# A change to a kernel

A Trainium2 kernel in Tile for eight cores. Each change is traced through the code before it is run; then its result is given, and at the end why.

## The inputs

From the reference program:

~~~python
D_MODEL = 2048
BATCH = 1
SEQ = 512
DEPTH = 1
CHUNK = 64
LEFT_CHUNKS = 8
BAND = LEFT_CHUNKS + 1
MIX_WIDTH = D_MODEL
ATTN_WIDTH = MIX_WIDTH // 2
POOL_WIDTH = MIX_WIDTH - ATTN_WIDTH
HEAD_DIM = 128
N_HEADS = ATTN_WIDTH // HEAD_DIM
REL_CLIP = 128
POOL_WINDOWS = (2, 4, 8, 16)
N_POOL_GROUPS = len(POOL_WINDOWS)
POOL_GROUP = POOL_WIDTH // N_POOL_GROUPS
IN_WIDTH = 3 * ATTN_WIDTH + POOL_WIDTH
D_FF = 5632
CONV_WIDTH = 3
NORM_EPS = 1e-6
kernel_name = "hybrid_chunked_attn_multiscale_pool_convffn"
_drawn_inputs = setup_float32
def setup_float32(seed: int = 0) -> dict:
    key = jax.random.key(0)
    ks = jax.random.split(key, 16)
    f32 = jnp.float32
    nrm = lambda k, shape, s: jax.random.normal(k, shape, f32) * s
    gain = lambda k, n: 1.0 + 0.02 * jax.random.normal(k, (DEPTH, n), f32)
    return {
        "x": nrm(ks[0], (BATCH, SEQ, D_MODEL), 1.0),
        "pre_mix_g": gain(ks[1], D_MODEL),
        "w_in": nrm(ks[2], (DEPTH, D_MODEL, IN_WIDTH), D_MODEL ** -0.5),
        "rel_bias": nrm(ks[3], (DEPTH, N_HEADS, 2 * REL_CLIP + 1), 0.1),
        "pool_w": nrm(ks[4], (DEPTH, N_POOL_GROUPS, POOL_GROUP, POOL_GROUP), POOL_GROUP ** -0.5),
        "pool_scale": gain(ks[5], POOL_WIDTH),
        "w_o": nrm(ks[6], (DEPTH, MIX_WIDTH, D_MODEL), MIX_WIDTH ** -0.5),
        "post_mix_g": gain(ks[7], D_MODEL),
        "pre_ffn_g": gain(ks[8], D_MODEL),
        "w_up": nrm(ks[9], (DEPTH, D_MODEL, 2 * D_FF), D_MODEL ** -0.5),
        "conv_w": nrm(ks[10], (DEPTH, CONV_WIDTH, 2 * D_FF), CONV_WIDTH ** -0.5),
        "conv_b": nrm(ks[11], (DEPTH, 2 * D_FF), 0.01),
        "w_down": nrm(ks[12], (DEPTH, D_FF, D_MODEL), D_FF ** -0.5),
        "post_ffn_g": gain(ks[13], D_MODEL),
    }
def setup_float32(seed=0):
    import zlib
    import numpy as np
    out = dict(_drawn_inputs(seed))
    spreads = {}
    factors = {'pre_mix_g': 3.249,
     'rel_bias': 5.425,
     'pool_scale': 3.342,
     'post_mix_g': 3.428,
     'pre_ffn_g': 3.434,
     'conv_b': 6.831,
     'post_ffn_g': 4.813}
    for name, (base, spread) in spreads.items():
        noise = np.random.default_rng([zlib.crc32(name.encode()), seed]).standard_normal(out[name].shape)
        drawn = base * np.exp(spread * noise) if base else spread * noise
        out[name] = __import__('jax').numpy.asarray(drawn.astype(out[name].dtype))
    for name, factor in factors.items():
        out[name] = (out[name] * factor).astype(out[name].dtype)
    return out
def setup_inputs():
    return {k: jnp.asarray(v).astype(jnp.bfloat16) for k, v in setup_float32(0).items()}
~~~

## The kernel

This version passes the check below.

~~~python
import concourse.bass as bass
from concourse import mybir
from concourse.masks import make_identity
AF = mybir.ActivationFunctionType
OP = mybir.AluOpType
BF = mybir.dt.bfloat16
F32 = mybir.dt.float32
I32 = mybir.dt.int32
AX = mybir.AxisListType.X
GROUPS = [list(range(8))]
NT = 4
T = 128
D = 2048
FF = 5632
FC = 704
EPS = 1e-6
def input_shard_spec():
    c8 = ("core_a", "core_b", "hbm")
    return {
        "rel_bias": (None, c8, None),
        "w_o": (None, None, c8),
        "w_down": (None, None, c8),
        "post_mix_g": (None, c8),
        "pre_ffn_g": (None, c8),
        "post_ffn_g": (None, c8),
    }
def kernel(tc, ins, outs):
    nc = tc.nc
    out = outs[0]
    x = ins["x"]
    from contextlib import ExitStack
    with ExitStack() as es:
        cst = es.enter_context(tc.sbuf_pool(name="cst", bufs=1))
        wk = es.enter_context(tc.sbuf_pool(name="wk", bufs=2))
        dram = es.enter_context(tc.tile_pool(name="dram", bufs=1, space=bass.MemoryType.DRAM))
        pp = es.enter_context(tc.psum_pool(name="pp", bufs=1))
        def ps(tag, bufs, dt=F32, n=512):
            return pp.tile([128, n], dt, name=tag, tag=tag, bufs=bufs)
        from concourse.mybir import EngineType as ET
        es.enter_context(tc.manual_schedule(engines={ET.PE, ET.Activation, ET.DVE, ET.Pool, ET.SP}))
        xq = cst.tile([128, 4, 2, 128], BF, name="xq")
        xqT = cst.tile([128, 4, 2, T], BF, name="xqT")
        xall = [cst.tile([128, 8, 2, T], BF, name=f"xall{c}", tag=f"xall{c}") for c in range(4)]
        ssq = cst.tile([128, 1], F32, name="ssq")
        ssall = cst.tile([128, 8, 1], F32, name="ssall")
        dss4 = cst.tile([128, NT], F32, name="dss4")
        rstd4 = cst.tile([128, NT], F32, name="rstd4")
        gate = cst.tile([1, 4], BF, name="gate")
        win = [cst.tile([128, 8, 4, 128], BF, name=f"win{h}", tag=f"win{h}") for h in range(2)]
        xoa = cst.tile([128, NT, 256], BF, name="xoa")
        xo = [xoa[:, t, :] for t in range(NT)]
        wo = cst.tile([128, 16, 256], BF, name="wo")
        wop = cst.tile([128, 8, 256], BF, name="wop", tag="wop")
        pwr = cst.tile([128, 8, 256], BF, name="pwr", tag="pwr")
        pwt = cst.tile([128, 8, 256], BF, name="pwt", tag="pwt")
        wupa = cst.tile([128, 16, 2, 256], BF, name="wupa")
        wupb = cst.tile([128, 16, 2, 448], BF, name="wupb")
        wdn = cst.tile([128, 44, 256], BF, name="wdn")
        ga_r = cst.tile([8, 128], BF, name="ga_r")
        gb_r = cst.tile([10, 128], BF, name="gb_r")
        cr = cst.tile([8, FC], BF, name="cr")
        g1b = cst.tile([128, 256], BF, name="g1b")
        g3b = cst.tile([128, 256], BF, name="g3b")
        bx = cst.tile([1, 512], BF, name="bx")
        hk = cst.tile([128, 256], BF, name="hk")
        bxd = dram.tile([1, 512], BF, name="bxd")
        dss = [dss4[:, t:t + 1] for t in range(NT)]
        zs = [cst.tile([128, 512], BF, name=f"z{t}") for t in range(NT)]
        qTs = [cst.tile([128, T], BF, name=f"qT{t}") for t in range(NT)]
        kT = cst.tile([128, NT * T], BF, name="kT")
        apT = [cst.tile([128, 2, T], BF, name=f"apT{t}") for t in range(NT)]
        apall = [cst.tile([128, 8, 2, T], BF, name=f"apall{t}", tag=f"x{t}") for t in range(NT)]
        wuph = cst.tile([128, 16, 2, 64], BF, name="wuph", tag="xall0")
        st = [cst.tile([128, 3], F32, name=f"st{t}") for t in range(NT)]
        stall = [cst.tile([128, 9, 3], F32, name=f"stall{t}") for t in range(NT)]
        mgs = [cst.tile([128, 256], F32, name=f"mg{t}") for t in range(NT)]
        h2s = [cst.tile([128, 2, T + 2], BF, name=f"h2s{t}") for t in range(NT)]
        h2all = [cst.tile([128, 8, 2, T + 2], BF, name=f"h2all{t}", tag="xall2" if t == 2 else f"h2all{t}") for t in range(NT)]
        lag_i = cst.tile([128, 2, 128], I32, name="lag_i", tag="x2_0")
        pos_i = cst.tile([128, 128], I32, name="pos_i", tag="x2_1")
        x2 = [cst.tile([128, 256], F32, name=f"x2_{t}", tag=f"x2_{t}") for t in range(NT)]
        acts = [cst.tile([128, 5, T], BF, name=f"acts{t}") for t in range(NT)]
        acth = [cst.tile([64, T], BF, name=f"acth{t}") for t in range(NT)]
        acta = [cst.tile([128, 8, 2, T], BF, name=f"acta{t}", tag=("pwr", "pwt", "wop", "xall3")[t]) for t in range(NT)]
        actb = [cst.tile([128, 8, 3, T], BF, name=f"actb{t}", tag=f"win{t % 2}") for t in range(NT)]
        acthall = [cst.tile([128, 8, T], BF, name=f"acthall{t}", tag=f"acthall{t % 2}") for t in range(NT)]
        s2 = [cst.tile([128, 1], F32, name=f"s2_{t}") for t in range(NT)]
        s2all = [cst.tile([128, 9, 1], F32, name=f"s2all{t}") for t in range(NT)]
        osl = [cst.tile([128, 256], BF, name=f"osl{t}") for t in range(NT)]
        oall = [cst.tile([128, 8, 256], BF, name=f"oall{t}", tag=f"x{t}") for t in range(NT)]
        ident = cst.tile([128, 128], BF, name="ident")
        anti = cst.tile([128, 128], BF, name="anti")
        ones = cst.tile([1, 128], BF, name="ones")
        m1 = cst.tile([1, 128], BF, name="m1")
        m2 = cst.tile([1, 128], BF, name="m2")
        mhalf = cst.tile([128, NT], F32, name="mhalf")
        band = cst.tile([128, 3, 128], BF, name="band")
        gaT = cst.tile([128, 8], F32, name="gaT")
        gbT = cst.tile([128, 10], F32, name="gbT")
        prT = cst.tile([128, 40], F32, name="prT")
        prH = cst.tile([128, 4], F32, name="prH")
        rstds = [rstd4[:, t:t + 1] for t in range(NT)]
        warm = cst.tile([1, 8], F32, name="warm")
        pwsrc = ins["pool_w"][0].rearrange("g (h p) d -> p (g h) d", p=128)
        for b in range(2):
            nc.scalar.dma_start(out=pwr[:, b * 4:b * 4 + 4, :], in_=pwsrc[:, b * 4:b * 4 + 4, :])
        pid = nc.sync.partition_id()
        nc.sync.dma_start(out=xq[:], in_=x[0, :, :].rearrange("t (c h e p) -> t c h (e p)", c=4, h=2, e=2)[
            bass.ds((pid // 2) * T, T), :, bass.ds(pid % 2, 1), :].rearrange("t c h (e p) -> t c (h e) p", e=2))
        nc.sync.dma_start(out=ga_r[:], in_=ins["pre_mix_g"][0, :].rearrange("(c h e p) -> h c e p", c=4, h=2, e=2)[
            bass.ds(pid % 2, 1), :, :, :].rearrange("h c e p -> (h c) e p"))
        wsrc = ins["w_in"][0, :, :].rearrange("(k p) (s c) -> p k s c", p=128, s=4)
        for k0, k1 in ((0, 4), (4, 8), (8, 12), (12, 14), (14, 16)):
            for s in range(4):
                nc.sync.dma_start(out=win[k0 // 8][:, k0 % 8:k0 % 8 + k1 - k0, s, :],
                                  in_=wsrc[:, k0:k1, s, bass.ds(pid * 128, 128)])
            if k0 == 0:
                nc.sync.dma_start(out=gb_r[0:2, :], in_=ins["pre_ffn_g"][0, :].rearrange("(k p) -> k p", p=128))
                nc.sync.dma_start(out=gb_r[2:10, :], in_=ins["pool_scale"][0, :].rearrange("(k p) -> k p", p=128))
                nc.sync.dma_start(out=cr[0:6, :], in_=ins["conv_w"][0].rearrange("t (v c) -> (t v) c", v=2)[:, bass.ds(pid * FC, FC)])
                nc.sync.dma_start(out=cr[6:8, :], in_=ins["conv_b"][0].rearrange("(v c) -> v c", v=2)[:, bass.ds(pid * FC, FC)])
        wosrc = ins["w_o"][0].rearrange("(k p) c -> p k c", p=128)
        for k0 in (8, 12, 0, 4):
            nc.sync.dma_start(out=wo[:, k0:k0 + 4, :], in_=wosrc[:, k0:k0 + 4, :])
        nc.sync.dma_start(out=xoa[:], in_=x[0, :, :].rearrange("(t p) c -> p t c", p=T)[:, :, bass.ds(pid * 256, 256)])
        nc.sync.dma_start(out=g1b[:], in_=ins["post_mix_g"][0:1, :].broadcast_to([128, 256]))
        late = []
        def load(out, in_, depth=3):
            d = nc.sync.dma_start(out=out, in_=in_)
            if len(late) >= depth:
                tc.add_manual_dep(d.ins, late[-depth].ins.name,
                                  mybir.DependencyInfo(mybir.DependencyClass.Sync, mybir.DependencyReason.DATA),
                                  reason="keep the DMA queue short")
            late.append(d)
        usrc = ins["w_up"][0].rearrange("(k p) (v c) -> p k v c", p=128, v=2)
        def load_wupa(i):
            k0, v = i // 2 * 4, i % 2
            load(wupa[:, k0:k0 + 4, v, :], usrc[:, k0:k0 + 4, v, bass.ds(pid * FC, 256)], min(max(len(late), 1), 3))
        for i in range(5):
            load_wupa(i)
        def load_wup():
            late.clear()
            late.append(R["ap0"])
            for i in range(5, 8):
                load_wupa(i)
            for k0 in range(0, 16, 2):
                for v in range(2):
                    load(wupb[:, k0:k0 + 2, v, :], usrc[:, k0:k0 + 2, v, bass.ds(pid * FC + 256, 448)])
        wds = ins["w_down"][0]
        wdr = wds.rearrange("(r f) c -> r f c", r=8)
        def load_wdn():
            load(g3b[:], ins["post_ffn_g"][0:1, :].broadcast_to([128, 256]))
            for r in range(8):
                load(wdn[:, r * 5:(r + 1) * 5, :], wdr[r, 0:640, :].rearrange("(j p) c -> p j c", p=128))
            for h in range(2):
                load(wdn[h * 64:(h + 1) * 64, 40:44, :],
                     wds.rearrange("(q h f) c -> h f q c", q=4, h=2)[h, 640:704, :, :])
        make_identity(nc, ident[:])
        nc.scalar.dma_start(out=bx[0:1, 0:257], in_=ins["rel_bias"][0, :, :])
        nc.vector.memset(warm[:], 0.0)
        nc.scalar.activation(out=warm[:, 0:1], in_=warm[:, 1:2], func=AF.Exp)
        def toeplitz():
            nc.gpsimd.memset(anti[:], 0.0)
            nc.gpsimd.affine_select(out=anti[:], in_=anti[:], compare_op=OP.not_equal, fill=1.0, base=-127,
                                    pattern=[[1, 128]], channel_multiplier=1)
            nc.gpsimd.tensor_copy(out=bx[0:1, 257:512], in_=bx[0:1, 256:257].broadcast_to([1, 255]))
            nc.gpsimd.iota(lag_i[:], pattern=[[128, 2], [1, 128]], base=0, channel_multiplier=-1)
            nc.gpsimd.iota(pos_i[:], pattern=[[1, 128]], base=1, channel_multiplier=0)
        def hankel():
            nc.scalar.dma_start(out=bxd[:], in_=bx[:])
            bxa = bxd[:]
            nc.scalar.dma_start(out=hk[:], in_=bass.AP(bxa.tensor, bxa.offset + 1, [[1, 128], [1, 256]]))
        nc.vector.memset(mhalf[:], -0.5)
        nc.vector.memset(ones[:], 1.0)
        nc.vector.memset(m1[:], 0.0)
        nc.vector.memset(m1[:, 0:64], 1.0)
        nc.vector.memset(m2[:], 0.0)
        nc.vector.memset(m2[:, 64:128], -1e30)
        nc.vector.memset(h2s[0][:, :, 0:2], 0.0)
        wtab = wk.tile([128, 4], F32, name="wtab", bufs=1)
        for g, w in enumerate((2, 4, 8, 16)):
            nc.vector.memset(wtab[:, g:g + 1], float(w))
        for t in range(NT):
            nc.vector.memset(stall[t][:, 8, :], 0.0)
            nc.vector.memset(stall[t][:, 8, 0:1], EPS)
            nc.vector.memset(s2all[t][:, 8, :], EPS)
        pid_v = nc.vector.partition_id()
        def bands():
            wv = wk.tile([128, 1], F32, name="wv", bufs=1)
            wr = wk.tile([128, 1], F32, name="wr", bufs=1)
            lag = mgs[0][:].rearrange("p (b f) -> p b f", b=2)
            msk = mgs[1][:].rearrange("p (b f) -> p b f", b=2)
            pos = mgs[2][:, 0:128]
            nc.vector.tensor_copy(out=wv[:], in_=wtab[:, bass.ds(pid_v // 2, 1)])
            nc.vector.reciprocal(out=wr[:], in_=wv[:])
            nc.vector.tensor_copy(out=lag, in_=lag_i[:])
            nc.vector.tensor_copy(out=pos, in_=pos_i[:])
            nc.vector.tensor_scalar(out=msk, in0=lag, scalar1=wv[:], scalar2=None, op0=OP.is_lt)
            nc.vector.scalar_tensor_tensor(out=msk, in0=lag, scalar=0.0, in1=msk, op0=OP.is_ge, op1=OP.mult)
            nc.vector.tensor_scalar(out=pos, in0=pos, scalar1=wv[:], scalar2=None, op0=OP.min)
            nc.vector.reciprocal(out=pos, in_=pos)
            nc.vector.tensor_tensor(out=pos, in0=pos, in1=msk[:, 0, :], op=OP.mult)
            nc.vector.tensor_tensor(out=band[:, 0, :], in0=pos, in1=ident[:], op=OP.subtract)
            nc.vector.scalar_tensor_tensor(out=band[:, 1, :], in0=msk[:, 0, :], scalar=wr[:], in1=ident[:],
                                           op0=OP.mult, op1=OP.subtract)
            nc.vector.tensor_scalar(out=band[:, 2, :], in0=msk[:, 1, :], scalar1=wr[:], scalar2=None, op0=OP.mult)
        def rsqrt(y, v):
            nc.gpsimd.tensor_tensor(out=y, in0=v, in1=mhalf[:, 0:y.shape[-1]], op=OP.pow)
        class Sends:
            def __init__(self, stream, outs_):
                self.es = ExitStack()
                self.cc = self.es.enter_context(tc.collective(replica_groups=GROUPS, sems=len(outs_), stream=stream,
                                                              shared_outs=[d for o in outs_ for d in o]))
                self.free = list(self.cc.sems)
            def send(self, *pairs):
                sem = self.free.pop(0)
                tot = 0
                for d, s, p in pairs:
                    tot += self.cc.remote_dma_broadcast_einops(d, s, remote_sem=sem, repeat=p)
                self.cc.wait_inc(sem, tot, acquire=[d for d, _, _ in pairs])
            def close(self):
                assert not self.free
                self.es.close()
        ops = []
        rings = {"tr": 2, "big": 4, "acc": 2, "cv": 4, "gel": 2}
        def op(eng, dur, fn, need=(), make=(), take=None, free=(), lat=0.0, fifo=None):
            ops.append(dict(eng=eng, dur=dur, fn=fn, need=list(need), make=list(make), take=take, free=list(free), lat=lat,
                            fifo=fifo))
        patience = {"PE": 0.4}
        def plan(known):
            done = {k: (v, None) for k, v in known.items()}
            free_at = {"PE": 22.0, "DVE": 15.0}
            taken = {r: [] for r in rings}
            taken["big"] = [("z", t) for t in range(4)]
            freed = {}
            holders = {}
            for o in ops:
                for f in o["free"]:
                    holders[f] = holders.get(f, 0) + 1
            left = list(range(len(ops)))
            order = []
            while left:
                first = {}
                queues = set()
                for n in left:
                    o = ops[n]
                    if o["fifo"] in queues:
                        continue
                    if o["fifo"]:
                        queues.add(o["fifo"])
                    e = o["eng"]
                    t0 = free_at.get(e, 0.0)
                    ok = True
                    for k in o["need"]:
                        if k not in done:
                            ok = False
                            break
                        tk, ek = done[k]
                        t0 = max(t0, tk + (0.0 if ek is None else 0.1 if ek == e else 0.2))
                    if not ok:
                        continue
                    if o["take"]:
                        q = taken[o["take"][0]]
                        d = rings[o["take"][0]]
                        if len(q) >= d:
                            if q[-d] not in freed:
                                continue
                            t0 = max(t0, freed[q[-d]] + 0.2)
                    if e not in first or t0 < first[e][0] - patience.get(e, 0.15):
                        first[e] = (t0, n)
                best = min(first.values()) if first else None
                assert best is not None, [ops[n]["need"] for n in left[:4]]
                t0, n = best
                o = ops[n]
                free_at[o["eng"]] = t0 + o["dur"]
                if o["take"]:
                    taken[o["take"][0]].append(o["take"][1])
                for f in o["free"]:
                    holders[f] -= 1
                    if not holders[f]:
                        freed[f] = t0 + o["dur"]
                for k in o["make"]:
                    done[k] = (t0 + o["dur"] + o["lat"], o["eng"])
                left.remove(n)
                order.append((t0, n))
            return [ops[n] for _, n in order]
        R = {}
        def open_block(name, outs_, need):
            def f():
                R[name] = Sends(name, outs_)
            op("Pool", 0.7, f, need, [name])
        def net(block, key, data, need, pairs):
            op("Pool", 0.15, lambda: R[block].send(*pairs), list(need) + [block], [(key, "sent")], lat=0.5)
            op("DMA", data, None, [(key, "sent")], [key], lat=0.25)
        def net_loads(name, n, dur, gate, depth=3):
            for i in range(n):
                op("DMA", dur, None, [gate if i < depth else (name, i - depth)], [(name, i)] + ([name] if i == n - 1 else []),
                   lat=1.7)
        junka = cst.tile([128, 256], BF, name="junka")
        junkb = cst.tile([128, 256], BF, name="junkb")
        prs = [cst.tile([128, (t + 1) * T], BF, name=f"pr{t}") for t in range(NT)]
        pTs = [cst.tile([128, (t + 1) * T], BF, name=f"pT{t}") for t in range(NT)]
        def small(name, n=1):
            return [cst.tile([128, n], F32, name=f"{name}{t}") for t in range(NT)]
        nmx, ssum, sm, r1, qq, v2, r2, sm2, r3 = (small("nmx"), small("ssum"), small("sm", 3), small("r1"), small("qq"),
                                                  small("v2"), small("r2"), small("sm2"), small("r3"))
        h2 = [cst.tile([128, 256], BF, name=f"h2_{t}") for t in range(2)]
        def sumsq():
            nc.scalar.activation(out=wdn[:, 0:4, :].rearrange("p k c -> p (k c)"),
                                 in_=xq[:].rearrange("p c e f -> p (c e f)"), func=AF.Square, scale=float(D) ** -0.5,
                                 accum_out=ssq[:])
        def x_pe(hh):
            tp = R["tx", hh] = ps("tr", 2, BF, 1024)
            for i in range(4):
                nc.tensor.transpose(tp[:, i * 128:(i + 1) * 128], xq[:, hh * 2 + i // 2, i % 2, :], ident[:])
        def x_ev(hh):
            nc.vector.tensor_tensor(out=xqT[:, hh * 2:hh * 2 + 2, :, :].rearrange("p c e f -> p (c e) f"),
                                    in0=R["tx", hh][:, 0:512].rearrange("p (k f) -> p k f", k=4),
                                    in1=gaT[:, hh * 4:(hh + 1) * 4].unsqueeze(2).broadcast_to([128, 4, 128]),
                                    op=OP.mult)
        def x_send(c):
            R["a"].send((xall[c][:], xqT[:, c, :, :], "R p e f -> S p R e f"))
        def x_stats():
            nc.vector.tensor_reduce(out=dss4[:], in_=ssall[:].rearrange("p (t h) s -> p t (h s)", h=2), axis=AX, op=OP.add)
            nc.vector.tensor_scalar(out=dss4[:], in0=dss4[:], scalar1=EPS, scalar2=None, op0=OP.add)
        def zmm(t, ks):
            if ks[0] == 0:
                R["z", t] = ps("big", 4)
            zp = R["z", t]
            for k in ks:
                c, h, e = k // 4, (k // 2) % 2, k % 2
                nc.tensor.matmul(zp[:], lhsT=xall[c][:, 2 * t + h, e, :],
                                 rhs=win[k // 8][:, k % 8, :, :].rearrange("p s c -> p (s c)"),
                                 start=(k == 0), stop=(k == 15))
        def zevac(t):
            nc.scalar.activation(out=zs[t][:], in_=R["z", t][:], func=AF.Copy, scale=rstds[t])
        def qk_pe(t):
            tq = R["qk", t] = ps("tr", 2, BF, 1024)
            nc.tensor.transpose(tq[:, 0:128], zs[t][:, 0:128], ident[:])
            nc.tensor.transpose(tq[:, 128:256], zs[t][:, 128:256], ident[:])
        def qk_ev(t):
            tq = R["qk", t]
            nc.vector.tensor_scalar(out=qTs[t][:], in0=tq[:, 0:128], scalar1=128.0 ** -0.5, scalar2=None, op0=OP.mult)
            nc.vector.tensor_copy(out=kT[:, t * T:(t + 1) * T], in_=tq[:, 128:256])
        def scores(t):
            n = (t + 1) * T
            sp = R["sp", t] = ps("big", 4)
            nc.tensor.matmul(sp[:, 0:n], lhsT=qTs[t][:], rhs=kT[:, 0:n], start=True, stop=False)
            if t >= 1:
                nc.tensor.matmul(sp[:, (t - 1) * T:t * T], lhsT=hk[:, 128:256], rhs=anti[:], start=False, stop=False)
            if t >= 2:
                nc.tensor.matmul(sp[:, 0:(t - 1) * T], lhsT=ones[:], rhs=bx[0:1, 256:256 + (t - 1) * T],
                                 start=False, stop=False)
            nc.tensor.matmul(sp[:, t * T:n], lhsT=m1[:], rhs=m2[:], start=False, stop=False)
            nc.tensor.matmul(sp[:, t * T:n], lhsT=hk[:, 0:128], rhs=anti[:], start=False, stop=True)
        def rowmax(t):
            nc.vector.reduce_max(out=nmx[t][:], in_=R["sp", t][:, 0:(t + 1) * T], axis=AX, negate=True)
        def expo(t):
            nc.scalar.activation(out=prs[t][:], in_=R["sp", t][:, 0:(t + 1) * T], func=AF.Exp, bias=nmx[t][:],
                                 accum_out=ssum[t][:])
        def normp(t):
            nc.vector.reciprocal(out=ssum[t][:], in_=ssum[t][:])
            nc.vector.tensor_scalar(out=prs[t][:], in0=prs[t][:], scalar1=ssum[t][:], scalar2=None, op0=OP.mult)
        def pt_pe(t):
            tp = R["pt", t] = ps("tr", 2, BF, 1024)
            for j in range(t + 1):
                nc.tensor.transpose(tp[:, j * T:(j + 1) * T], prs[t][:, j * T:(j + 1) * T], ident[:])
        def pt_ev(t):
            nc.vector.tensor_copy(out=pTs[t][:], in_=R["pt", t][:, 0:(t + 1) * T])
        def pv(t):
            o = R["pv", t] = ps("acc", 2)
            for j in range(t + 1):
                nc.tensor.matmul(o[:, 0:128], lhsT=zs[j][:, 256:384], rhs=pTs[t][:, j * T:(j + 1) * T],
                                 start=(j == 0), stop=(j == t))
        def pv_ev(t):
            R[f"ap{t}"] = nc.scalar.copy(out=apT[t][:, 0, :], in_=R["pv", t][:, 0:128])
        def pool_pe(t):
            o = R["pl", t] = ps("acc", 2)
            nc.tensor.matmul(o[:, 0:T], lhsT=zs[t][:, 384:512], rhs=band[:, 0 if t == 0 else 1, :], start=True,
                             stop=(t == 0))
            if t:
                nc.tensor.matmul(o[:, 0:T], lhsT=zs[t - 1][:, 384:512], rhs=band[:, 2, :], start=False, stop=True)
        def pool_ev(t):
            nc.scalar.copy(out=apT[t][:, 1, :], in_=R["pl", t][:, 0:T])
        def params_pe():
            tp = R["par"] = ps("tr", 2, BF, 1024)
            for j in range(5):
                nc.tensor.transpose(tp[:, j * 8:(j + 1) * 8], cr[:, j * 128:(j + 1) * 128], ident[0:8, 0:8])
            nc.tensor.transpose(tp[0:64, 40:48], cr[:, 640:704], ident[0:8, 0:8])
            nc.tensor.transpose(tp[:, 48:58], gb_r[:], ident[0:10, 0:10])
        def params_ev():
            tp = R["par"]
            nc.vector.tensor_copy(out=gbT[:], in_=tp[:, 48:58])
            nc.vector.tensor_copy(out=prT[:], in_=tp[:, 0:40])
            hv = tp[0:64, 40:48].rearrange("p (i v) -> p i v", v=2)
            for v in range(2):
                nc.vector.tensor_copy(out=prH[v * 64:(v + 1) * 64, :], in_=hv[:, :, v])
        def pwt_pe(i):
            tp = R["pw", i] = ps("acc", 2, BF, 1024)
            for q in range(4):
                b = i * 4 + q
                for h in range(2):
                    nc.tensor.transpose(tp[:, q * 256 + h * 128:q * 256 + (h + 1) * 128],
                                        pwr[:, (b // 2) * 2 + h, (b % 2) * 128:(b % 2 + 1) * 128], ident[:])
        def pwt_ev(i, qs):
            for q in qs:
                b = i * 4 + q
                nc.scalar.activation(out=pwt[:, b, :], in_=R["pw", i][:, q * 256:(q + 1) * 256], func=AF.Copy,
                                     scale=gbT[:, 2 + b:3 + b])
        def wop_pe(g):
            o = R["wop", g] = ps("big", 4)
            for h in range(2):
                for dh in range(2):
                    nc.tensor.matmul(o[:, h * 256:(h + 1) * 256], lhsT=pwt[:, g * 2 + dh, h * 128:(h + 1) * 128],
                                     rhs=wo[:, 8 + g * 2 + dh, :], start=(dh == 0), stop=(dh == 1))
        def wop_ev(g):
            nc.vector.tensor_copy(out=wop[:, g * 2:g * 2 + 2, :], in_=R["wop", g][:].rearrange("p (h c) -> p h c", h=2))
        def mix(t, i):
            if i == 0:
                R["mix", t] = ps("acc", 2)
            mp = R["mix", t]
            for r in range(4 * i, 4 * i + 4):
                nc.tensor.matmul(mp[:, 0:256], lhsT=apall[t][:, r, 0, :], rhs=wo[:, r, :], start=(r == 0), stop=False)
                nc.tensor.matmul(mp[:, 0:256], lhsT=apall[t][:, r, 1, :], rhs=wop[:, r, :], start=False, stop=(r == 7))
        def m_sq(t):
            nc.scalar.activation(out=junka[:], in_=R["mix", t][:, 0:256], func=AF.Square, scale=float(D) ** -0.5,
                                 accum_out=st[t][:, 0:1])
        def m_g(t):
            nc.vector.tensor_tensor(out=mgs[t][:], in0=R["mix", t][:, 0:256], in1=g1b[:], op=OP.mult)
        def m_x(t):
            nc.vector.scalar_tensor_tensor(out=junkb[:], in0=mgs[t][:], scalar=2.0 / D, in1=xo[t], op0=OP.mult,
                                           op1=OP.mult, accum_out=st[t][:, 1:2])
        def m_gsq(t):
            nc.scalar.activation(out=junka[:], in_=mgs[t][:], func=AF.Square, scale=float(D) ** -0.5,
                                 accum_out=st[t][:, 2:3])
        def stsum(t):
            nc.vector.tensor_reduce(out=sm[t][:], in_=stall[t][:].rearrange("p r s -> p s r"), axis=AX, op=OP.add)
        def norm_a(t):
            nc.vector.reciprocal(out=qq[t][:], in_=sm[t][:, 0:1])
            nc.vector.tensor_scalar(out=qq[t][:], in0=sm[t][:, 2:3], scalar1=qq[t][:], scalar2=dss[t], op0=OP.mult,
                                    op1=OP.add)
        def norm_b(t):
            nc.gpsimd.tensor_scalar(out=v2[t][:], in0=sm[t][:, 1:2], scalar1=r1[t][:], scalar2=qq[t][:], op0=OP.mult,
                                    op1=OP.add)
            rsqrt(r2[t][:], v2[t][:])
        def resid(t):
            nc.vector.scalar_tensor_tensor(out=x2[t][:], in0=mgs[t][:], scalar=r1[t][:], in1=xo[t], op0=OP.mult,
                                           op1=OP.add)
        def h2calc(t):
            nc.scalar.activation(out=h2[t % 2][:], in_=x2[t][:], func=AF.Copy, scale=r2[t][:])
        def h2_pe(t):
            tp = R["h2", t] = ps("tr", 2, BF, 1024)
            for j in range(2):
                nc.tensor.transpose(tp[:, j * 128:(j + 1) * 128], h2[t % 2][:, j * 128:(j + 1) * 128], ident[:])
        def h2_ev0(t):
            nc.scalar.activation(out=h2s[t][:, 0, 2:T + 2], in_=R["h2", t][:, 0:128], func=AF.Copy, scale=gbT[:, 0:1])
        def h2_ev1(t):
            nc.vector.tensor_scalar(out=h2s[t][:, 1, 2:T + 2], in0=R["h2", t][:, 128:256], scalar1=gbT[:, 1:2],
                                    scalar2=None, op0=OP.mult)
            if t:
                nc.vector.tensor_copy(out=h2s[t][:, :, 0:2], in_=h2s[t - 1][:, :, T:T + 2])
        def up_mm(t, j, v):
            u = R["u", t, j, v] = ps("big", 4)
            hv = h2all[t][:].rearrange("p r j f -> p (r j) f")
            for k in range(16):
                if j == 5:
                    w = wuph[:, k, :, :].rearrange("p v c -> p (v c)")
                elif j < 2:
                    w = wupa[:, k, v, j * 128:(j + 1) * 128]
                else:
                    w = wupb[:, k, v, (j - 2) * 128:(j - 1) * 128]
                nc.tensor.matmul(u[:, 0:T + 2], lhsT=w, rhs=hv[:, k, :], start=(k == 0), stop=(k == 15))
        def pcol(j, v, i):
            return prH[:, i:i + 1] if j == 5 else prT[:, j * 8 + i * 2 + v:j * 8 + i * 2 + v + 1]
        def conv_a(t, j, v):
            c = R["c", t, j, v] = wk.tile([128, T], F32, name="cv", bufs=4)
            nc.scalar.activation(out=c[:], in_=R["u", t, j, v][:, 2:T + 2], func=AF.Identity, scale=pcol(j, v, 2),
                                 bias=pcol(j, v, 3))
        def conv_v(t, j, v):
            c, u = R["c", t, j, v], R["u", t, j, v]
            for i in (1, 0):
                nc.vector.scalar_tensor_tensor(out=c[:], in0=u[:, i:T + i], scalar=pcol(j, v, i), in1=c[:], op0=OP.mult,
                                               op1=OP.add)
        def gelu(t, j):
            n = 64 if j == 5 else 128
            g = R["g", t, j] = wk.tile([128, T], F32, name="gel", bufs=2)
            nc.scalar.activation(out=g[0:n, :], in_=R["c", t, j, 0][0:n, :], func=AF.Gelu_apprx_tanh)
            if j == 5:
                vv = R["vv", t] = wk.tile([64, T], F32, name="vvh", bufs=2)
                nc.scalar.copy(out=vv[:], in_=R["c", t, 5, 0][64:128, :])
        def glu(t, j):
            g = R["g", t, j]
            if j == 5:
                nc.vector.tensor_tensor(out=acth[t][:], in0=g[0:64, :], in1=R["vv", t][:], op=OP.mult)
            else:
                nc.vector.tensor_tensor(out=acts[t][:, j, :], in0=g[:], in1=R["c", t, j, 1][:], op=OP.mult)
        def act_outs(t):
            return [[actb[t][:], acthall[t][0:64, :, :]]]
        def o_outs(t):
            return [[s2all[t][:, 0:8, :]], [oall[t][:]]]
        def merge_half(t):
            nc.vector.tensor_copy(out=acthall[t][64:128, 0::2, :], in_=acthall[t][0:64, 1::2, :])
        def down_a(t):
            yp = R["y", t] = ps("acc", 2)
            for r in range(8):
                for j in range(2):
                    nc.tensor.matmul(yp[:, 0:256], lhsT=acta[t][:, r, j, :], rhs=wdn[:, r * 5 + j, :],
                                     start=(r == 0 and j == 0), stop=False)
        def down_b(t):
            yp = R["y", t]
            for r in range(8):
                for j in range(2, 5):
                    nc.tensor.matmul(yp[:, 0:256], lhsT=actb[t][:, r, j - 2, :], rhs=wdn[:, r * 5 + j, :], start=False,
                                     stop=False)
            for q in range(4):
                nc.tensor.matmul(yp[:, 0:256], lhsT=acthall[t][:, 2 * q, :], rhs=wdn[:, 40 + q, :], start=False,
                                 stop=(q == 3))
        def y_sq(t):
            R["ysq", t] = nc.scalar.activation(out=junka[:], in_=R["y", t][:, 0:256], func=AF.Square,
                                               scale=float(D) ** -0.5, accum_out=s2[t][:])
        def y_g(t):
            nc.vector.tensor_tensor(out=mgs[t][:], in0=R["y", t][:, 0:256], in1=g3b[:], op=OP.mult)
        def y_sum(t):
            nc.vector.tensor_reduce(out=sm2[t][:], in_=s2all[t][:].rearrange("p r s -> p s r"), axis=AX, op=OP.add)
        def y_out(t):
            nc.vector.scalar_tensor_tensor(out=osl[t][:], in0=mgs[t][:], scalar=r3[t][:], in1=x2[t][:], op0=OP.mult,
                                           op1=OP.add)
        def store(t):
            d = nc.sync.dma_start(out=out[0, t * T:(t + 1) * T, :], in_=oall[t][:].rearrange("p r f -> p (r f)"))
            if t == 2:
                tc.add_manual_dep(d.ins, R["ysq", 3].ins.name,
                                  mybir.DependencyInfo(mybir.DependencyClass.Sync, mybir.DependencyReason.DATA),
                                  reason="let the last statistics pass first")
        def store_half(t, h):
            (nc.scalar if h else nc.sync).dma_start(out=out[0, t * T + h * 64:t * T + (h + 1) * 64, :],
                                                    in_=oall[t][h * 64:(h + 1) * 64, :, :].rearrange("p r f -> p (r f)"))
        R["a"] = Sends("a", [[xall[0][:]], [xall[1][:]], [ssall[:]], [xall[2][:]], [xall[3][:]]]
                       + [[apall[t][:]] for t in range(NT)] + [[stall[t][:, 0:8, :]] for t in range(NT)]
                       + [[h2all[t][:]] for t in range(2)])
        wp = ps("acc", 2)
        def keep_warm(n):
            for _ in range(n):
                nc.tensor.matmul(wp[:, 0:128], lhsT=ident[:], rhs=ident[:], start=True, stop=True)
        keep_warm(28)
        tp = ps("tr", 2, BF, 1024)
        nc.tensor.transpose(tp[:, 0:8], ga_r[:], ident[0:8, 0:8])
        nc.vector.tensor_copy(out=gaT[:], in_=tp[:, 0:8])
        sumsq()
        for hh in range(2):
            x_pe(hh)
            x_ev(hh)
        keep_warm(40)
        toeplitz()
        x_send(0)
        x_send(1)
        R["a"].send((ssall[:], ssq[:], "R p s -> S p R s"))
        hankel()
        nc.gpsimd.tensor_copy(out=gate[:, 0:1], in_=win[0][0:1, 4, 0, 0:1])
        x_send(2)
        x_stats()
        rsqrt(rstd4[:], dss4[:])
        nc.gpsimd.tensor_copy(out=gate[:, 1:2], in_=win[1][0:1, 0, 0, 0:1])
        x_send(3)
        bands()
        for k0, k1 in ((0, 4), (4, 8), (8, 12)):
            for t in range(NT):
                zmm(t, range(k0, k1))
        def close_block(name, need, make):
            op("Pool", 0.0, lambda: R[name].close(), need, [make])
        def attention(t):
            n = t + 1
            op("Activation", 0.58, lambda: zevac(t), [("z", t)], [("zs", t)], free=[("z", t)])
            op("PE", 0.14, lambda: pool_pe(t), [("zs", i) for i in range(max(t - 1, 0), n)], [("pl", t)],
               take=("acc", ("pl", t)))
            op("Activation", 0.17, lambda: pool_ev(t), [("pl", t)], [("app", t)], free=[("pl", t)])
            op("PE", 0.14, lambda: qk_pe(t), [("zs", t)], [("tq", t)], take=("tr", ("tq", t)))
            op("DVE", 0.27, lambda: qk_ev(t), [("tq", t)], [("qk", t)], free=[("tq", t)])
            op("PE", 0.2 + 0.1 * n, lambda: scores(t), [("qk", i) for i in range(n)], [("sp", t)],
               take=("big", ("sp", t)))
            op("DVE", 0.08 + 0.13 * n, lambda: rowmax(t), [("sp", t)], [("nmx", t)])
            op("Activation", 0.24 + 0.11 * n, lambda: expo(t), [("nmx", t)], [("pr", t)], free=[("sp", t)])
            op("DVE", 0.34 + 0.04 * n, lambda: normp(t), [("pr", t)], [("prn", t)])
            op("PE", 0.07 * n, lambda: pt_pe(t), [("prn", t)], [("tpt", t)], take=("tr", ("tpt", t)))
            op("DVE", 0.07 + 0.067 * n, lambda: pt_ev(t), [("tpt", t)], [("pT", t)], free=[("tpt", t)])
            op("PE", 0.07 * n, lambda: pv(t), [("pT", t)], [("pv", t)], take=("acc", ("pv", t)))
            op("Activation", 0.17, lambda: pv_ev(t), [("pv", t)], [("ap", t)], free=[("pv", t)])
        def wop_prep():
            op("PE", 0.2, params_pe, ["cr"], ["tpar"], take=("tr", "tpar"))
            op("DVE", 0.35, params_ev, ["tpar"], ["par"], free=["tpar"])
            for i in range(2):
                op("PE", 0.53, lambda i=i: pwt_pe(i), ["pw"], [("tpw", i)], take=("acc", ("tpw", i)))
                for q in range(4):
                    op("Activation", 0.37, lambda i=i, q=q: pwt_ev(i, (q,)), [("tpw", i), "par"], [("pwt", i, q)],
                       free=[("tpw", i)] if q == 3 else ())
            for g in range(4):
                op("PE", 0.54, lambda g=g: wop_pe(g), ["wop", ("pwt", g // 2, 2 * (g % 2)), ("pwt", g // 2, 2 * (g % 2) + 1)],
                   [("wp", g)], take=("big", ("wp", g)))
                op("DVE", 0.61, lambda g=g: wop_ev(g), [("wp", g)], [("wope", g)], free=[("wp", g)])
        def mixer(t):
            op("PE", 1.06, lambda: mix(t, 0), [("apall", t), "wo"] + [("wope", g) for g in range(2)], [("mix0", t)],
               take=("acc", ("mix", t)))
            op("PE", 1.06, lambda: mix(t, 1), [("mix0", t)] + [("wope", g) for g in range(2, 4)], [("mix", t)])
            op("DVE", 0.36, lambda: m_g(t), [("mix", t)], [("mg", t)], free=[("mix", t)])
            op("Activation", 0.36, lambda: m_sq(t), [("mix", t)], [("sa", t)], free=[("mix", t)])
            op("DVE", 0.4, lambda: m_x(t), [("mg", t)], [("sb", t)])
            op("Activation", 0.41, lambda: m_gsq(t), [("mg", t)], [("sc", t)])
            net("a", ("st", t), 0.05, [("sa", t), ("sb", t), ("sc", t)],
                [(stall[t][:, 0:8, :], st[t][:], "R p s -> S p R s")])
            op("DVE", 0.12, lambda: stsum(t), [("st", t)], [("sm", t)])
            op("Pool", 0.51, lambda: rsqrt(r1[t][:], sm[t][:, 0:1]), [("sm", t)], [("r1", t)])
            op("DVE", 0.45, lambda: norm_a(t), [("sm", t)], [("qq", t)])
            op("Pool", 1.0, lambda: norm_b(t), [("r1", t), ("qq", t)], [("r2", t)])
            op("DVE", 0.42, lambda: resid(t), [("r1", t)], [("x2", t)])
            op("Activation", 0.32, lambda: h2calc(t), [("x2", t), ("r2", t)] + ([("h2_", t - 2)] if t >= 2 else []), [("h2", t)])
            op("PE", 0.14, lambda: h2_pe(t), [("h2", t)], [("h2_", t)], take=("tr", ("h2_", t)))
            op("Activation", 0.26, lambda: h2_ev0(t), [("h2_", t)], [("h2a", t)], free=[("h2_", t)])
            op("DVE", 0.3, lambda: h2_ev1(t), [("h2_", t)] + ([("h2a", t - 1), ("h2b", t - 1)] if t else []),
               [("h2b", t)], free=[("h2_", t)])
            net("a" if t < 2 else "b", ("h2all", t), 1.48, [("h2a", t), ("h2b", t)], [(h2all[t][:], h2s[t][:], "R p j f -> S p R j f")])
        def send_ap(t):
            net("a", ("apall", t), 1.46, [("ap", t), ("app", t)], [(apall[t][:], apT[t][:], "R p j f -> S p R j f")])
        def up(t, js):
            for j in js:
                w = "wupa" if j < 2 else "wuph" if j == 5 else "wupb"
                vs = (0,) if j == 5 else (0, 1)
                for v in vs:
                    op("PE", 1.09, lambda j=j, v=v: up_mm(t, j, v), [("h2all", t), w], [("u", t, j, v)],
                       take=("big", ("u", t, j, v)), fifo="up")
                    op("Activation", 0.34, lambda j=j, v=v: conv_a(t, j, v), [("u", t, j, v)], [("ca", t, j, v)],
                       take=("cv", ("c", t, j, v)), fifo="cv")
                    op("DVE", 0.55, lambda j=j, v=v: conv_v(t, j, v), [("ca", t, j, v)], [("c", t, j, v)],
                       free=[("u", t, j, v)])
                op("Activation", 0.5 if j == 5 else 0.3, lambda j=j: gelu(t, j), [("c", t, j, v) for v in vs] + ["gelu"],
                   [("g", t, j)], take=("gel", ("g", t, j)), fifo="gel", free=[("c", t, j, 0)])
                op("DVE", 0.27, lambda j=j: glu(t, j), [("g", t, j)], [("act", t, j)],
                   free=[("g", t, j)] + ([("c", t, j, 1)] if j < 5 else []))
        def send_a(B, t):
            net(B, ("acta", t), 1.5, [("act", t, 0), ("act", t, 1)], [(acta[t][:], acts[t][:, 0:2, :], "R p j f -> S p R j f")])
        def send_b(B, t):
            net(B, ("actb", t), 2.6, [("act", t, j) for j in range(2, 6)],
                [(actb[t][:], acts[t][:, 2:5, :], "R p j f -> S p R j f"),
                 (acthall[t][0:64, :, :], acth[t][:], "R p f -> S p R f")])
            op("DVE", 0.35, lambda: merge_half(t), [("actb", t)], [("acth", t)])
        def down(B, t):
            op("PE", 2.11, lambda: down_a(t), [("acta", t), "wdn"], [("ya", t)], take=("acc", ("y", t)))
            op("PE", 3.7, lambda: down_b(t), [("ya", t), ("actb", t), ("acth", t)], [("y", t)])
            op("Activation", 0.36, lambda: y_sq(t), [("y", t)], [("s2", t)], free=[("y", t)])
            op("DVE", 0.4, lambda: y_g(t), [("y", t)], [("yg", t)], free=[("y", t)])
            net(B, ("s2all", t), 0.05, [("s2", t)], [(s2all[t][:, 0:8, :], s2[t][:], "R p s -> S p R s")])
        def finish(B, t):
            op("DVE", 0.12, lambda: y_sum(t), [("s2all", t)], [("sm2", t)])
            op("Pool", 0.51, lambda: rsqrt(r3[t][:], sm2[t][:]), [("sm2", t)], [("r3", t)])
            op("DVE", 0.4, lambda: y_out(t), [("r3", t), ("yg", t)], [("o", t)])
            if t < 3:
                net(B, ("oall", t), 1.46, [("o", t)], [(oall[t][:], osl[t][:], "R p f -> S p R f")])
                op("SP", 0.5, lambda: store(t), [("oall", t)] + ([("s2", 3)] if t == 2 else []), [("done", t)])
            else:
                for h in range(2):
                    net(B, ("oall", t, h), 0.73, [("o", t)], [(oall[t][h * 64:(h + 1) * 64, :, :],
                                                              osl[t][h * 64:(h + 1) * 64, :], "R p f -> S p R f")])
                    op("Activation" if h else "SP", 0.5, lambda h=h: store_half(t, h), [("oall", t, h)], [("done", t, h)])
        for t in range(NT):
            op("PE", 1.06, lambda t=t: zmm(t, range(12, 16)), ["w15"], [("z", t)])
        for t in range(3):
            attention(t)
            send_ap(t)
            if t == 0:
                wop_prep()
        mixer(0)
        attention(3)
        send_ap(3)
        mixer(1)
        mixer(2)
        op("Activation", 1.4, lambda: nc.scalar.activation(out=warm[:, 0:1], in_=warm[:, 1:2], func=AF.Gelu_apprx_tanh),
           [("pr", 3)], ["gelu"])
        op("SP", 0.1, load_wup, [("ap", 0)], ["wupl"])
        op("SP", 0.1, load_wdn, ["wupl"], ["wdnl"])
        net_loads("wupa", 3, 0.78, "wupl")
        net_loads("wupb", 16, 0.69, "wupa")
        net_loads("wdn", 11, 0.98, "wupb")
        mixer(3)
        close_block("a", [("apall", t) for t in range(NT)]
                    + [("st", t) for t in range(NT)] + [("h2all", t) for t in range(2)], "a.")
        open_block("b", [[h2all[2][:]], [h2all[3][:]]], ["a."] + [("z", t) for t in range(NT)])
        up(0, (0, 1))
        for t in (1, 2):
            up(t, (0, 1))
        close_block("b", [("h2all", 2), ("h2all", 3)], "b.")
        open_block("c", [[acta[t][:]] for t in range(NT)] + act_outs(0) + act_outs(1) + o_outs(0),
                   ["b.", ("mix", 3)] + [("z", t) for t in range(NT)])
        for t in range(3):
            send_a("c", t)
        up(0, (2, 3, 4))
        op("DVE", 0.62, lambda: nc.vector.tensor_copy(out=wuph[:], in_=wupb[:, :, :, 384:448]), ["wupb", ("z", 3)], ["wuph"])
        up(0, (5,))
        send_b("c", 0)
        up(3, (0, 1))
        send_a("c", 3)
        up(1, (2, 3, 4, 5))
        send_b("c", 1)
        down("c", 0)
        finish("c", 0)
        up(2, (2, 3, 4, 5))
        close_block("c", [("oall", 0), ("actb", 1), ("acta", 3)], "c.")
        open_block("d", act_outs(2) + o_outs(1), ["c.", ("y", 0)])
        send_b("d", 2)
        down("d", 1)
        finish("d", 1)
        up(3, (2, 3, 4, 5))
        close_block("d", [("oall", 1), ("actb", 2)], "d.")
        open_block("e", act_outs(3) + o_outs(2) + o_outs(3) + [[]], ["d.", ("y", 1), ("mix", 3)])
        send_b("e", 3)
        down("e", 2)
        finish("e", 2)
        down("e", 3)
        finish("e", 3)
        close_block("e", [("oall", 2), ("oall", 3, 0), ("oall", 3, 1)], "e.")
        known = {"a": 5.0, "w15": 22.0, "cr": 11.0, "pw": 5.0, "wop": 24.9, "wo": 26.5}
        for o in plan(known):
            if o["fn"]:
                o["fn"]()
~~~

## The check

Each version is built for the chip and then run in the instruction-level simulator with its race detector on. The run must end, and the outputs must be finite and agree with the reference within bounds. A version can fail by a data race, a semaphore race, a deadlock, NaN or inf, wrong values, a read of memory that it has not written, or a refusal by the build. The simulator fills memory that was never written with NaN and refuses most reads of bytes that still belong to an earlier tile. Tile gives a tile its slot at its first write; tiles of one tag take their slots in the order in which the code first writes them, while other ready work may be reordered; a deadlock over slots is found when the kernel is built.

## Change 1, to the kernel above

~~~diff
--- before.py
+++ after.py
@@ -14,6 +14,28 @@
 FF = 5632
 FC = 704
 EPS = 1e-6
+ORDER = (
+    1, 19, 2, 39, 20, 0, 54, 55, 3, 4, 56, 5, 7, 21, 6, 8, 88, 9, 23, 89, 57, 10, 22, 42, 58, 11, 31, 43, 24, 12,
+    59, 25, 32, 90, 13, 33, 14, 60, 15, 26, 16, 34, 61, 44, 17, 142, 143, 144, 40, 27, 91, 45, 28, 92, 18, 46, 62,
+    93, 30, 47, 29, 35, 94, 41, 48, 145, 37, 49, 95, 36, 50, 146, 63, 69, 51, 64, 141, 52, 38, 65, 96, 70, 53, 66,
+    67, 97, 72, 71, 149, 73, 74, 103, 98, 68, 75, 99, 104, 100, 76, 147, 101, 77, 79, 152, 78, 106, 105, 102, 80,
+    107, 122, 108, 81, 109, 82, 148, 83, 123, 84, 85, 110, 155, 86, 111, 113, 150, 174, 112, 125, 124, 87, 114, 115,
+    127, 126, 175, 128, 116, 158, 117, 176, 177, 195, 118, 119, 153, 179, 178, 120, 129, 151, 198, 180, 196, 130,
+    132, 121, 131, 197, 203, 133, 199, 134, 200, 181, 156, 206, 135, 182, 193, 194, 184, 204, 161, 201, 136, 205,
+    183, 211, 154, 137, 207, 138, 185, 186, 214, 159, 208, 212, 139, 187, 213, 209, 219, 202, 140, 210, 215, 188,
+    216, 222, 189, 220, 162, 190, 217, 221, 191, 227, 157, 223, 218, 224, 192, 230, 228, 225, 229, 235, 164, 231,
+    226, 275, 243, 244, 163, 232, 238, 236, 245, 247, 237, 233, 165, 251, 234, 239, 240, 248, 254, 252, 241, 253,
+    259, 166, 255, 242, 249, 256, 262, 168, 260, 257, 261, 250, 267, 263, 258, 264, 270, 268, 169, 265, 269, 276,
+    266, 271, 246, 272, 284, 277, 273, 171, 278, 287, 285, 274, 279, 172, 286, 292, 288, 280, 167, 281, 289, 295,
+    293, 160, 290, 294, 282, 302, 291, 296, 297, 305, 303, 298, 304, 310, 306, 299, 170, 300, 283, 313, 307, 311,
+    301, 312, 308, 318, 314, 309, 315, 173, 321, 319, 316, 320, 326, 322, 317, 323, 346, 327, 324, 328, 380, 325,
+    347, 329, 348, 330, 331, 349, 332, 334, 350, 351, 352, 353, 335, 333, 381, 337, 336, 338, 339, 340, 341, 342,
+    354, 343, 382, 383, 344, 357, 355, 356, 362, 358, 375, 345, 376, 359, 365, 363, 384, 360, 364, 370, 385, 361,
+    366, 367, 392, 371, 386, 387, 368, 372, 395, 369, 393, 388, 373, 394, 389, 400, 396, 374, 397, 377, 390, 403,
+    401, 398, 402, 408, 378, 404, 399, 391, 405, 411, 409, 406, 410, 416, 407, 412, 413, 421, 422, 426, 379, 417,
+    414, 418, 415, 419, 420, 427, 423, 424, 438, 429, 428, 425, 430, 431, 432, 439, 433, 434, 435, 436, 440, 441,
+    442, 437, 443, 444, 445, 446, 447, 450, 448, 451, 449, 453, 452,
+)
 def input_shard_spec():
     c8 = ("core_a", "core_b", "hbm")
     return {
@@ -222,68 +244,8 @@
                 assert not self.free
                 self.es.close()
         ops = []
-        rings = {"tr": 2, "big": 4, "acc": 2, "cv": 4, "gel": 2}
         def op(eng, dur, fn, need=(), make=(), take=None, free=(), lat=0.0, fifo=None):
-            ops.append(dict(eng=eng, dur=dur, fn=fn, need=list(need), make=list(make), take=take, free=list(free), lat=lat,
-                            fifo=fifo))
-        patience = {"PE": 0.4}
-        def plan(known):
-            done = {k: (v, None) for k, v in known.items()}
-            free_at = {"PE": 22.0, "DVE": 15.0}
-            taken = {r: [] for r in rings}
-            taken["big"] = [("z", t) for t in range(4)]
-            freed = {}
-            holders = {}
-            for o in ops:
-                for f in o["free"]:
-                    holders[f] = holders.get(f, 0) + 1
-            left = list(range(len(ops)))
-            order = []
-            while left:
-                first = {}
-                queues = set()
-                for n in left:
-                    o = ops[n]
-                    if o["fifo"] in queues:
-                        continue
-                    if o["fifo"]:
-                        queues.add(o["fifo"])
-                    e = o["eng"]
-                    t0 = free_at.get(e, 0.0)
-                    ok = True
-                    for k in o["need"]:
-                        if k not in done:
-                            ok = False
-                            break
-                        tk, ek = done[k]
-                        t0 = max(t0, tk + (0.0 if ek is None else 0.1 if ek == e else 0.2))
-                    if not ok:
-                        continue
-                    if o["take"]:
-                        q = taken[o["take"][0]]
-                        d = rings[o["take"][0]]
-                        if len(q) >= d:
-                            if q[-d] not in freed:
-                                continue
-                            t0 = max(t0, freed[q[-d]] + 0.2)
-                    if e not in first or t0 < first[e][0] - patience.get(e, 0.15):
-                        first[e] = (t0, n)
-                best = min(first.values()) if first else None
-                assert best is not None, [ops[n]["need"] for n in left[:4]]
-                t0, n = best
-                o = ops[n]
-                free_at[o["eng"]] = t0 + o["dur"]
-                if o["take"]:
-                    taken[o["take"][0]].append(o["take"][1])
-                for f in o["free"]:
-                    holders[f] -= 1
-                    if not holders[f]:
-                        freed[f] = t0 + o["dur"]
-                for k in o["make"]:
-                    done[k] = (t0 + o["dur"] + o["lat"], o["eng"])
-                left.remove(n)
-                order.append((t0, n))
-            return [ops[n] for _, n in order]
+            ops.append(fn)
         R = {}
         def open_block(name, outs_, need):
             def f():
@@ -591,7 +553,7 @@
                 op("PE", 0.53, lambda i=i: pwt_pe(i), ["pw"], [("tpw", i)], take=("acc", ("tpw", i)))
                 for q in range(4):
                     op("Activation", 0.37, lambda i=i, q=q: pwt_ev(i, (q,)), [("tpw", i), "par"], [("pwt", i, q)],
-                       free=[("tpw", i)] if q == 3 else ())
+                       free=[("tpw", i)])
             for g in range(4):
                 op("PE", 0.54, lambda g=g: wop_pe(g), ["wop", ("pwt", g // 2, 2 * (g % 2)), ("pwt", g // 2, 2 * (g % 2) + 1)],
                    [("wp", g)], take=("big", ("wp", g)))
@@ -715,7 +677,6 @@
         down("e", 3)
         finish("e", 3)
         close_block("e", [("oall", 2), ("oall", 3, 0), ("oall", 3, 1)], "e.")
-        known = {"a": 5.0, "w15": 22.0, "cr": 11.0, "pw": 5.0, "wop": 24.9, "wo": 26.5}
-        for o in plan(known):
-            if o["fn"]:
-                o["fn"]()
+        for n in ORDER:
+            if ops[n]:
+                ops[n]()
~~~

### Trace

1. The diff, in its order.
- A module tuple `ORDER` of integers is added. It fixes the sequence in which the closures run, and so touches every buffer and ring indirectly.
- `rings`, `patience` and `plan` go, and `op` now does `ops.append(fn)`, dropping durations, needs, takes and frees.
- In `wop_prep`, `free=` becomes `[("tpw", i)]` for every q.
- The tail drops `known` and `plan(known)`, and runs `ops[n]()` for n in `ORDER` when it is not None.

2. Do removed names survive elsewhere? `rings`, `patience`, `known` and `plan` were used only in `plan` and the tail. `op` keeps its signature, so every call still binds. `net` and `net_loads` append `None` for DMA entries, and `if ops[n]` skips these. The `free=` edit feeds an argument that `op` ignores, so it cannot act at run time.

3. The indices need a map, because a shift by one would break everything. In append order: zmm 0-3; attention(0) 4-16 with its send 17-18; wop_prep 19-38; attention(1) 39-53; attention(2) 54-68; mixer(0) 69-87; attention(3) 88-102; mixer(1) 103-121; mixer(2) 122-140; warm Gelu 141; loads 142-143; load placeholders 144-173; mixer(3) 174-192; close a 193, open b 194. Then up(0) 195-210, up(1) 211-226, up(2) 227-242, close b 243, open c 244, send_a 245-250, up(0) 251-274, wuph 275, j=5 276-280, send_b 281-283, up(3) 284-299, send_a 300-301, up(1) 302-330, send_b 331-333, down and finish for 0 334-345, up(2) 346-374, c/d 375-376, send_b 377-379, tile 1's down 380-391, up(3) 392-420, d/e 421-422, send_b 423-425, tile 2's 426-437, tile 3's 438-452, close e 453. The total is 454, matching the largest entry, 453.

4. Does any entry run before its producer? First trips: 1, 19, 2, 39 give zmm(1), params_pe, zmm(2), zevac(1). Entry 55, pool_pe(2), needs zs[1] and zs[2], from 39 and 54, both earlier. Scores(2) at 59 needs 8, 43 and 58, all earlier. Scores(3) at 93 also follows 92. wop_pe(0) at 31 follows 23 and 22; wop_pe(1) at 33 follows 24 and 25; wop_pe(2) at 35 follows 27 and 28; wop_pe(3) at 37 follows 30 and 29. The swapped q order is harmless, since each q writes its own `pwt[:, b, :]`.

5. Mixer: 70, the second half of mix(0), needs wop_ev 36 and 38, both earlier. Entry 80, norm_b(0), follows 78 and 79. Entry 82 follows 80 and 81. Entry 119, h2_ev1(1), copies from `h2s[0]`, written by 84 and 85. Entries 138 and 190 follow 118/119 and 137/138. `R["ap0"]` is set by 16, before load_wup at 142. `R["ysq", 3]` is set by 440, before store(2) at 437 in the last row.

6. Could PSUM `acc` (two slots) take a tile before the older occupant's readers are traced? Tiles in order: wp, pl2 (55), pl0 (5), pw0 (21), pl3 (89), pv0 (15), pw1 (26), pl1 (40), pv1 (50), mix0 (69), pv2 (65), mix1 (103), pv3 (99), mix2 (122), mix3 (174), y1 (380), y0 (334), y2 (426), y3 (438). From pw0 on, the tile two back is read earlier in each case: pw0 after pl2's 56; pv0 after 22-25, all four present; pw1 after 90; pv1 after 27, 28, 30, 29; mix0 after 41; mix3 after 100; y1 after 124/125; y0 after 176/177; y2 after 382/383; y3 after 336/337. All hold. Running y1 before y0 swaps slots without a cycle.

7. `big`, four slots: z0-z3, sp0 (9), wp0 (31), sp2 (59), wp1 (33), sp1 (44), sp3 (93), wp2 (35), wp3 (37). sp0 comes after zevac(0) at 4. wp1 reuses z3's slot, after 88. sp1 follows expo(0) at 11, sp3 follows 32, wp2 follows 61, wp3 follows 34. The first u (195) follows 46. Middle: u(1,0,0) at 211 follows 196/197; u(0,5) at 276 follows 260/261. Late: u(3,5) at 416 follows 401/402. No cycle appears.

8. `tr`: params (19), tq0, tq2, tq1, pt0, tq3, pt1, pt2, pt3, h2_0 to h2_3. tq2 at 57 follows 20; pt1 at 48 follows 14; h2_0 at 83 follows 64; h2_2 at 136 follows 84/85. Closed.

9. SBUF `cv`, four, and `gel`, two. The fifth cv tile, 212, follows gelu 201. 215 follows glu 202. Middle: 296 reuses c(0,5)'s slot after 279, which also contains the `vv` copy of rows 64-128. Last: 417 takes c(3,3,0)'s slot after 406. For gel, 217 follows 202, 298 follows 280, and 419 follows 407. These hold.

10. Semaphore counts, since `Sends` pops in call order and `close` asserts an empty list. Block a: 15 outs; sends 5 initial, 17, 52, 67, 101, 75, 109, 128, 180, 86, 120 make 15 before 193. b: 139 and 191 before 243. c: 245, 247, 249, 281, 300, 331, 338, 343 make 8 before 375. d: 384, 389, 377 make 3 before 421. e: 423, 430, 435, 442, 447, 450 make 6 before 453. Each opening precedes its first send. Entry 453 runs before store 452, but the send for that half, 450, is already traced, just as store(0) at 345 follows close c. The order is the same on all cores, so no core sends in another sequence.

11. Are tags handed over after last readers? `acta` takes pwr, pwt, wop and xall3: open c at 244 follows mix(3) at 175 and all zmm. wuph (275) takes xall0 after zmm. actb2 takes win0's tag after down_b(0): 335 precedes 376. actb3 follows 381 before 422. oall0 takes x0 after mix(0). merge 283, 333, 379 and 425 follow their send_b and precede 335, 381, 427 and 439.

12. Do waits disappear with the planner? `plan` emitted no semaphore: it only sorted closures. Tile's tracked dependencies, the manual dependencies in `load` and `store`, and `wait_inc` all remain. Instruction shapes, operands and space are unchanged. The Trainium skill says compute queues other than TensorE are strict FIFO and matmuls stay in program order; a topological sequence per engine therefore gives no circular wait.

13. Weighing: every dependency and ring followed comes out forward. The riskiest access is `down_a(1)` at 380 taking an `acc` slot ahead of tile 0; it closes because 124 and 125, the readers of mix2, are already traced. Close e before the final store is next, and closes on send 450 preceding it. The forecast is that the frozen order behaves as a valid schedule and the check is met.

Verdict before the run: it passes the check (chance of passing: 94 in 100).

### Result

The version passed the check.

## Why change 1 passed

A near version deadlocked:

~~~text
concourse.bass_interp.DeadlockException: Deadlock detected!
Tile acc_605 (needed by I-606, InstMatmult from kernel.py::335) is waiting for a slot of tag 'acc' (without tag= or offset=, a tile's tag is its name) of pool 'pp' (bufs=2); all of that tag's slots are held by acc_573, acc_591.
If the tiles on a line above must be live at the same time, raise bufs= for their tag or give some of them another tag.
Core 0, ins I-608, InstMatmult from kernel.py::301 deadlocked waiting for instruction I-606, InstMatmult from kernel.py::335 to start in instruction I-608
[cut]
~~~

From that version to this one (the hunks that bear on the fault; one other is left out):

~~~diff
--- before.py
+++ after.py
@@ -16,24 +16,24 @@
 EPS = 1e-6
 ORDER = (
-    19, 0, 20, 1, 4, 7, 5, 39, 3, 8, 6, 9, 88, 2, 10, 11, 21, 12, 54, 13, 42, 22, 26, 14, 43, 25, 28, 15, 91, 57,
-    16, 44, 24, 58, 17, 142, 30, 143, 144, 45, 23, 33, 92, 29, 89, 59, 18, 34, 90, 46, 37, 60, 27, 31, 47, 61, 146,
-    38, 48, 40, 35, 49, 41, 145, 32, 50, 55, 93, 51, 36, 56, 52, 69, 94, 147, 62, 95, 53, 63, 70, 141, 64, 96, 148,
-    65, 71, 97, 72, 73, 149, 74, 103, 98, 66, 150, 75, 67, 99, 76, 104, 68, 100, 77, 101, 79, 78, 106, 105, 80, 102,
-    81, 108, 122, 107, 82, 109, 152, 83, 123, 84, 85, 110, 153, 86, 111, 174, 113, 151, 125, 112, 124, 87, 114, 126,
-    127, 175, 115, 128, 116, 155, 177, 176, 117, 195, 118, 119, 129, 154, 179, 178, 120, 130, 156, 132, 198, 131,
-    196, 121, 180, 133, 134, 203, 197, 199, 200, 135, 158, 204, 136, 206, 157, 137, 138, 201, 205, 181, 159, 202,
-    211, 207, 193, 182, 194, 184, 161, 208, 214, 139, 212, 183, 160, 209, 213, 185, 219, 140, 186, 215, 210, 216,
-    187, 222, 220, 162, 217, 221, 188, 227, 190, 189, 223, 218, 191, 224, 230, 228, 192, 225, 229, 235, 231, 226,
-    275, 165, 232, 238, 236, 243, 244, 164, 237, 233, 251, 245, 247, 234, 239, 163, 240, 254, 252, 168, 241, 253,
-    259, 255, 242, 167, 249, 256, 262, 260, 166, 257, 261, 267, 171, 263, 258, 264, 270, 170, 268, 265, 269, 169,
-    276, 271, 266, 272, 250, 284, 277, 273, 278, 287, 285, 274, 173, 279, 286, 292, 172, 288, 280, 281, 289, 295,
-    246, 293, 290, 294, 302, 296, 291, 282, 297, 334, 303, 298, 304, 299, 300, 248, 305, 283, 310, 306, 301, 307,
-    313, 311, 308, 312, 318, 309, 314, 315, 380, 319, 316, 320, 317, 335, 321, 336, 337, 338, 326, 322, 339, 323,
-    346, 340, 327, 341, 324, 328, 349, 325, 347, 342, 329, 348, 343, 354, 350, 330, 351, 331, 344, 357, 355, 352,
-    356, 362, 332, 353, 358, 345, 359, 365, 363, 360, 364, 370, 366, 361, 367, 375, 376, 392, 333, 371, 368, 372,
-    395, 393, 369, 373, 394, 381, 374, 396, 377, 397, 398, 378, 399, 400, 383, 382, 384, 379, 403, 401, 385, 402,
-    408, 386, 404, 387, 405, 411, 388, 409, 406, 410, 389, 416, 412, 407, 390, 413, 426, 417, 414, 418, 415, 391,
-    421, 422, 419, 420, 427, 423, 424, 438, 428, 429, 425, 430, 431, 432, 439, 433, 434, 435, 436, 441, 440, 442,
-    437, 443, 444, 445, 446, 447, 450, 448, 451, 449, 452, 453,
+    1, 19, 2, 39, 20, 0, 54, 55, 3, 4, 56, 5, 7, 21, 6, 8, 88, 9, 23, 89, 57, 10, 22, 42, 58, 11, 31, 43, 24, 12,
+    59, 25, 32, 90, 13, 33, 14, 60, 15, 26, 16, 34, 61, 44, 17, 142, 143, 144, 40, 27, 91, 45, 28, 92, 18, 46, 62,
+    93, 30, 47, 29, 35, 94, 41, 48, 145, 37, 49, 95, 36, 50, 146, 63, 69, 51, 64, 141, 52, 38, 65, 96, 70, 53, 66,
+    67, 97, 72, 71, 149, 73, 74, 103, 98, 68, 75, 99, 104, 100, 76, 147, 101, 77, 79, 152, 78, 106, 105, 102, 80,
+    107, 122, 108, 81, 109, 82, 148, 83, 123, 84, 85, 110, 155, 86, 111, 113, 150, 174, 112, 125, 124, 87, 114, 115,
+    127, 126, 175, 128, 116, 158, 117, 176, 177, 195, 118, 119, 153, 179, 178, 120, 129, 151, 198, 180, 196, 130,
+    132, 121, 131, 197, 203, 133, 199, 134, 200, 181, 156, 206, 135, 182, 193, 194, 184, 204, 161, 201, 136, 205,
+    183, 211, 154, 137, 207, 138, 185, 186, 214, 159, 208, 212, 139, 187, 213, 209, 219, 202, 140, 210, 215, 188,
+    216, 222, 189, 220, 162, 190, 217, 221, 191, 227, 157, 223, 218, 224, 192, 230, 228, 225, 229, 235, 164, 231,
+    226, 275, 243, 244, 163, 232, 238, 236, 245, 247, 237, 233, 165, 251, 234, 239, 240, 248, 254, 252, 241, 253,
+    259, 166, 255, 242, 249, 256, 262, 168, 260, 257, 261, 250, 267, 263, 258, 264, 270, 268, 169, 265, 269, 276,
+    266, 271, 246, 272, 284, 277, 273, 171, 278, 287, 285, 274, 279, 172, 286, 292, 288, 280, 167, 281, 289, 295,
+    293, 160, 290, 294, 282, 302, 291, 296, 297, 305, 303, 298, 304, 310, 306, 299, 170, 300, 283, 313, 307, 311,
+    301, 312, 308, 318, 314, 309, 315, 173, 321, 319, 316, 320, 326, 322, 317, 323, 346, 327, 324, 328, 380, 325,
+    347, 329, 348, 330, 331, 349, 332, 334, 350, 351, 352, 353, 335, 333, 381, 337, 336, 338, 339, 340, 341, 342,
+    354, 343, 382, 383, 344, 357, 355, 356, 362, 358, 375, 345, 376, 359, 365, 363, 384, 360, 364, 370, 385, 361,
+    366, 367, 392, 371, 386, 387, 368, 372, 395, 369, 393, 388, 373, 394, 389, 400, 396, 374, 397, 377, 390, 403,
+    401, 398, 402, 408, 378, 404, 399, 391, 405, 411, 409, 406, 410, 416, 407, 412, 413, 421, 422, 426, 379, 417,
+    414, 418, 415, 419, 420, 427, 423, 424, 438, 429, 428, 425, 430, 431, 432, 439, 433, 434, 435, 436, 440, 441,
+    442, 437, 443, 444, 445, 446, 447, 450, 448, 451, 449, 453, 452,
 )
 def input_shard_spec():
~~~

The place most easily broken is the two-slot `acc` ring when `pv(0)` takes the slot of `pwt_pe(0)`. That tile has four readers on ScalarE, entries 22 to 25. The deciding rule, from the message and the setting, is that once all of its tag's slots are held, a tile gets a slot only when an earlier holder has had its last use, here when that holder's readers are done. Here `tc.manual_schedule` adds that ScalarE's instructions keep the order in which the kernel wrote them.

In the passing `ORDER`, 23, 22, 24 and 25 all precede 15, and every other `acc` tile that the tuple places also comes after the readers of the tile two back in that ring.

The near `ORDER` has `22, 26, 14, 43, 25, 28, 15, 91, 57, 16, 44, 24`, with 23 later. Tile `acc_605` fits the `pv(0)` tile: its matmul stands 34 lines below the first transpose of `qk_pe`, matching 335 and 301, so I-608 fits entry 91. The held `acc_573` and `acc_591` are the tiles of 21 and 26: if tiles and instructions share one count, as `acc_605`, I-606 and I-608 suggest, counting from 573 at entry 21 through 12, 54, 13, 42 and 22 gives 591 at 26, and 14, 43, 25 and 28 then give 605 at 15. `pv(0)` waits for 24 and 23; these follow 16, `pv_ev(0)`, on ScalarE, and 16 waits for `pv(0)`. The other holder cannot free its slot either, since its readers 30, 29 and 27 also follow 16.

The `free=` edit is inert at run time, since `op` keeps only `fn`. In the first kernel the same `if q == 3` was safe: the four `pwt_ev` ops tie in `plan`, and a later one must be earlier by 0.15 to win.

On a chip. No chip run of this version is shown, and a pass in the simulator leaves that open.

The trace in hindsight. The forecast was right. Step 6 decided it: "pv0 after 22-25, all four present" is exactly the relation that the near version lacks, and the recounted `acc` sequence agrees with the printed tuple. Step 4 called the swapped q order harmless on the ground of separate `pwt` writes, which does not cover the slot; step 6 supplied that. Step 12's topological argument holds only together with the ring checks of steps 6 to 9. The result settles the doubts over y1 before y0 and over closing block e before the last store. No step rested on left-out lines.

To carry over. When a planner is replaced by a frozen order, check for every tile of a small ring that all readers of the tile whose slot it takes stand earlier, above all where several readers may run in any order and a later entry on their engine depends on the new tile.
